# A change to a kernel

A Trainium2 kernel in raw Bass. Each change is traced through the code before it is run; then its result is given, and at the end why.

## The inputs

From the reference program:

~~~python
D_MODEL = 1024
BATCH = 1
SEQ = 128
DEPTH = 2
DEC_BATCH = 1
DEC_SEQ = 512
PAST_LEN = 128
GRID_W = 64
HEAD_DIM = 64
N_GROUPS = 4
GROUP_W = D_MODEL // N_GROUPS
MIX_W = N_GROUPS * GROUP_W
GROUP_HEADS = GROUP_W // HEAD_DIM
CHUNK = 128
NA_KH = 8
NA_KW = 16
NA_QB_W = 16
NA_KB_W = 2 * NA_KW
MLA_Q_RANK = D_MODEL // 4
MLA_KV_RANK = D_MODEL // 8
MLA_NOPE = 64
MLA_ROPE = 32
MLA_V = 64
MLA_SCALE = (MLA_NOPE + MLA_ROPE) ** -0.5
SWA_KV_HEADS = GROUP_HEADS // 2
SWA_GROUP = GROUP_HEADS // SWA_KV_HEADS
SWA_WIN = 128
PEER_HEADS = 8
PEER_N_KEYS = 128
PEER_TOPK = 16
PEER_HALF = 128
N_EXPERTS = PEER_N_KEYS * PEER_N_KEYS
Q_BLOCK = 128
TOKEN_BLOCK = 128
ROPE_BASE = 10000.0
LN_EPS = 1e-5
NEG_INF = -1e30
ALPHA = (2 * DEPTH) ** 0.25
BETA = (8 * DEPTH) ** -0.25
A_COLS = 2 * GROUP_W
B_COLS = 3 * GROUP_W
C_COLS = MLA_Q_RANK + MLA_KV_RANK + MLA_ROPE
D_COLS = (GROUP_HEADS + 2 * SWA_KV_HEADS) * HEAD_DIM
IN_COLS = A_COLS + B_COLS + C_COLS + D_COLS
~~~

The reference program's inputs, by name, type and shape:

~~~text
x_prompt: float32 [1, 128, 1024]
x_sample: float32 [1, 512, 1024]
cache_nat_k: float32 [1, 2, 4, 128, 64]
cache_nat_v: float32 [1, 2, 4, 128, 64]
cache_mla_ckv: float32 [1, 2, 128, 128]
cache_mla_krope: float32 [1, 2, 128, 32]
cache_swa_k: float32 [1, 2, 2, 128, 64]
cache_swa_v: float32 [1, 2, 2, 128, 64]
c: float32 [1, 1024]
c_ctx: float32 [1024]
w_in: float32 [2, 1024, 2208]
w_out: float32 [2, 1024, 1024]
out_norm_g: float32 [2, 1024]
w_ada: float32 [2, 1024, 6144]
b_ada: float32 [2, 6144]
ln1_g: float32 [2, 1024]
ln1_b: float32 [2, 1024]
ln2_g: float32 [2, 1024]
ln2_b: float32 [2, 1024]
a_norm_g: float32 [2, 256]
a_norm_b: float32 [2, 256]
a_w_s: float32 [2, 4, 128, 128]
a_b_s: float32 [2, 4, 128]
nat_rpb: float32 [2, 4, 15, 31]
mla_q_norm_g: float32 [2, 256]
mla_w_uq: float32 [2, 256, 384]
mla_kv_norm_g: float32 [2, 128]
mla_w_ukv: float32 [2, 128, 512]
swa_sinks: float32 [2, 4]
peer_w_q: float32 [2, 1024, 2048]
peer_sub_keys: float32 [2, 2, 128, 128]
peer_u: float32 [2, 16384, 1024]
peer_v: float32 [2, 16384, 1024]
~~~

## The kernel

This version passes the check below. Parts that the changes do not touch are left out, as marked.

~~~python
from contextlib import ExitStack
import numpy as np
import concourse.bass as bass
from concourse import mybir
F32 = mybir.dt.float32
U32 = mybir.dt.uint32
ACT = mybir.ActivationFunctionType
ALU = mybir.AluOpType
AX = mybir.AxisListType.X
ds = bass.ds
P = 128
DEPTH, D = 2, 1024
KD = D // P
SEQ, DEC_SEQ, GRID_W = 128, 512, 64
NLAT = DEC_SEQ // P
NBLK = 1 + NLAT
NSLOT = NBLK + 1
CTX = NSLOT - 1
H, HD, GW = 4, 64, 256
QR, KVR, NOPE, ROPE, VD = 256, 128, 64, 32, 64
CH = NOPE + ROPE
IN_COLS = 2 * GW + 3 * GW + QR + KVR + ROPE + 8 * HD
C_B, C_C, C_D = 2 * GW, 5 * GW, 5 * GW + QR + KVR + ROPE
ROWS = DEC_SEQ // GRID_W
NA_KH, NA_KW = 8, 16
NDR = 2 * NA_KH - 2
RPB_PAD = GRID_W
RPB_ROW = 160
PH, PK, TOPK = 8, 128, 16
# ... lines 30 to 36 left out
MOD = 6 * KD
ADA_PIECES = 6 * D // 512
# ... lines 39 to 42 left out
W_COLS = W_IN
PIECE = 512
WP = KD * PIECE
# ... lines 46 to 68 left out
    def __init__(self, layer, block, first, heads, begin=False, end=False, ended=None):
        self.layer, self.block, self.first, self.heads = layer, block, first, heads
# ... lines 71 to 81 left out
        self.before = block * PH + first + layer * (NBLK * PH)
# ... lines 83 to 86 left out
def build(nc, a):
    es = ExitStack()
    with es:
# ... lines 90 to 92 left out
        def sem(name):
            s = es.enter_context(nc.semaphore(name))
            sems.append(s)
            return s
        x_dram = nc.dram_tensor("x_state", [NBLK, P, D], F32).ap()
# ... lines 98 to 101 left out
        toep_dram = nc.dram_tensor("bias_rows", [DEPTH, P, H * NDR * GRID_W], F32).ap()
        gate_dram = nc.dram_tensor("gate_state", [NBLK, P, NSEL], F32).ap()
        W = sb("W", [P, W_COLS])
        ktB = sb("ktB", [P, 2, NSLOT * P])
        ktC = sb("ktC", [CH, H, NSLOT * P])
        ktD = sb("ktD", [P, NSLOT * P])
        vB = sb("vB", [P, NSLOT, GW])
        vC = sb("vC", [P, NSLOT, GW])
        vD = sb("vD", [P, NSLOT, 2 * HD])
        toep = sb("toep", [P, H, ROWS * GRID_W])
        band = sb("band", [P, NLAT * P])
        ident = sb("ident", [P, P])
        iota16 = sb("iota16", [P, TOPK], U32)
        aux = sb("aux", [P, 5 * D])
        big = sb("big", [P, 3 * 2 * (NLAT + 1) * P + 32])
        hT = sb("hT", [P, KD, P])
        xs = sb("xs", [P, D])
        condT = sb("condT", [P, KD, 2])
        condS = sb("condS", [P, KD, 2])
        modr = sb("modr", [2 * MOD, P])
        modb = sb("modb", [P, 2, MOD])
        sinks = sb("sinks", [P, H])
        a_b = sb("a_b", [P, H])
        neg_half = sb("neg_half", [P, 4])
# ... lines 126 to 134 left out
        x2e = sb("x2e", [P, D])
# ... lines 136 to 147 left out
        bc = aux[:, 0:3 * D].rearrange("p (a n) -> p a n", a=3)
        xa = aux[:, 3 * D:4 * D]
        ob = aux[:, 4 * D:5 * D]
        ended_tiles = [xa, bc[:, 0, :], bc[:, 1, :], bc[:, 2, :]]
        w_in = [W[:, c * WP:c * WP + KD * min(PIECE, IN_COLS - c * PIECE)].rearrange("p (k n) -> p k n", k=KD)
                for c in range(IN_PIECES)]
        at = [0]
        def part(n):
            v = aux[:, at[0]:at[0] + n]
# ... lines 157 to 160 left out
        w_ukv = part(H * (NOPE + VD)).rearrange("p (h n) -> p h n", h=H)
        a_wT = part(H * P).rearrange("p (h n) -> p h n", h=H)
        a_g, a_bb = part(GW), part(GW)
        mq_g, mkv_g = part(QR), part(KVR)
        rope_t = part(ROPE_COLS)
        gz = part(2 * GW)
        vn = part(GW)
# ... lines 168 to 173 left out
        z = big[:, 0:IN_COLS]
        spill = big[:, IN_COLS:IN_COLS + SP_COLS]
        qc = big[:, IN_COLS + SP_COLS:IN_COLS + SP_COLS + H * CH]
        ropeB = xs[:, 0:6 * HD]
        zr = xs[:, 6 * HD:12 * HD]
        hflat = hT[:, :, :].rearrange("p k n -> p (k n)")
        IN_ORDER = [2, 3, 4, 0, 1]
        KEYS = (NLAT + 1) * P
        qT = xs[:, 0:SP_A]
        qTC = xs[0:CH, SP_A:SP_A + H * P]
        sS = big[:, 0:2 * KEYS].rearrange("p (a n) -> p a n", a=2)
        pr = big[:, 2 * KEYS:4 * KEYS].rearrange("p (a n) -> p a n", a=2)
        prT = big[:, 4 * KEYS:6 * KEYS].rearrange("p (a n) -> p a n", a=2)
        w_out = W[:, 0:KD * D].rearrange("p (k n) -> p k n", k=KD)
        og_bc = W[:, Q_PIECES * WP:Q_PIECES * WP + D]
        sc2_bc = toep[:, 0:2, :].rearrange("p h n -> p (h n)")
        sh2_bc = toep[:, 2:4, :].rearrange("p h n -> p (h n)")
        RC = 2 * PH * P
        w_q = [W[:, c * WP:(c + 1) * WP].rearrange("p (k n) -> p k n", k=KD) for c in range(Q_PIECES)]
        Q_KEPT = 2
        Q_ORDER = list(range(Q_PIECES - Q_KEPT, Q_PIECES)) + list(range(Q_PIECES - Q_KEPT))
        assert (Q_PIECES - Q_KEPT) * WP >= KD * D and Q_PIECES * WP + D <= W_COLS
        rt = W[:, 0:4 * RC].rearrange("p (a n) -> p a n", a=4)
# ... lines 197 to 203 left out
        sv = big[:, 0:256].rearrange("p (g k) -> p g k", k=TOPK)
        si = big[:, 256:512].bitcast(U32).rearrange("p (g k) -> p g k", k=TOPK)
        sif = big[:, 512:768].rearrange("p (g k) -> p g k", k=TOPK)
        fv = big[:, 768:896].rearrange("p (h k) -> p h k", k=TOPK)
        fi = big[:, 896:1024].bitcast(U32).rearrange("p (h k) -> p h k", k=TOPK)
        fpart = big[:, 1024:1280].bitcast(U32).rearrange("p (a s) -> p a s", a=2)
        id_rc = big[:, 1280:1536].rearrange("p (a s) -> p a s", a=2)
        eidf = big[:, 1536:1664]
        fe = big[:, 1664:1792].rearrange("p (h k) -> p h k", k=TOPK)
        ps = es.enter_context(nc.psum_tensor("ps", [P, 8 * 512], F32))
        def bank(i, n=512, parts=P):
            return ps[0:parts, i * 512:i * 512 + n]
        acc_ps = ps[:, 6 * 512:8 * 512]
        x2_ps = ps[:, 4 * 512:6 * 512]
        loaded = sem("loaded")
        loaded2 = sem("loaded2")
        x_loaded = sem("x_loaded")
        stored = sem("stored")
        x2_stored = sem("x2_stored")
# ... lines 223 to 234 stand in the diff
        kv_ctx = sem("kv_ctx")
        kv_sb = sem("kv_sb")
        xT_done = sem("xT_done")
        hT_sb = sem("hT_sb")
        z_done = sem("z_done")
        gelu_done = sem("gelu_done")
        z_act = sem("z_act")
        z_dve = sem("z_dve")
# ... lines 243 to 291 left out
        end_in = sem("end_in")
        end_chain = sem("end_chain")
        end_var = sem("end_var")
        end_rstd = sem("end_rstd")
        end_done = sem("end_done")
        end_stored = sem("end_stored")
        all_sems = range(sems[0].num, sems[-1].num + 1)
# ... lines 299 to 304 stand in the diff
            n = [0]
            def link(ins):
                n[0] += 1
                ins.then_inc(s, 1)
                eng.wait_ge(s, n[0])
            return link
        def row(ap):
            return ap.broadcast_to([P, ap.shape[-1]])
        def mod_row(L, s, m):
            return row(mod_dram[L, s:s + 1, m * KD:(m + 1) * KD, :].rearrange("b c n -> b (c n)"))
        def of_block(ap, b):
            return ap[ds(b, 1), :, :].rearrange("b p n -> (b p) n")
        def layer_norm(link, dve, x, g, b_, out, stats, agg, var, rs, var_sem, pow_sem, pow_n):
# ... lines 318 to 324 left out
            return dve.tensor_tensor(out, x, b_, ALU.add)
        def experts_sync(sp, E):
            if E is not None and E.begin:
                sp.dma_start(eid_e[:, :], of_block(eid_dram, E.block)).then_inc(ids_in, 16)
                if E.ended is not None:
                    last_sum_in(sp, E.layer, E.ended, ended_tiles)
                sp.dma_start(x2e[:, :], of_block(x2_dram, E.block)).then_inc(e_in, 16)
                sp.dma_start(gates_e[:, :], of_block(gate_dram, E.block)).then_inc(e_in, 16)
        def last_sum_in(sp, layer, block, tiles):
            s = 0 if isinstance(block, int) and block == 0 else 1
            sp.dma_start(tiles[0], of_block(x_dram, block)).then_inc(end_in, 16)
# ... lines 336 to 338 left out
        def last_sum(dve, tiles):
            link = chain(dve, end_chain)
            link(dve.tensor_tensor(acc[:, :], acc[:, :], acc_ps, ALU.add))
            dve.wait_ge(end_in, 64)
            link(dve.tensor_tensor(acc[:, :], acc[:, :], tiles[1], ALU.mult))
            link(dve.scalar_tensor_tensor(acc[:, :], tiles[0], ALPHA, acc[:, :], ALU.mult, ALU.add))
            layer_norm(link, dve, acc[:, :], tiles[2], tiles[3], tiles[0], st12e, mve, vee[:, :], rstde[:, :],
                       end_var, end_rstd, 1).then_inc(end_done, 1)
        def last_sum_rstd(pool):
            pool.wait_ge(end_var, 1)
            pool.tensor_tensor(rstde[:, :], vee[:, :], neg_half[:, 0:1], ALU.pow).then_inc(end_rstd, 1)
        def experts_sync_ended(sp, E):
            if E is not None and E.ended is not None:
                sp.wait_ge(end_done, 1)
                sp.dma_start(of_block(x_dram, E.ended), ended_tiles[0]).then_inc(end_stored, 16)
        def experts_gpsimd_ended(pool, E):
            if E is not None and E.ended is not None:
                last_sum_rstd(pool)
        def experts_vector_ended(dve, E):
            if E is not None and E.begin:
                if E.ended is not None:
# ... lines 360 to 362 left out
        def experts_sync_end(sp, E):
            if E is None:
                return
            if E.end:
# ... lines 367 to 371 left out
                sp.dma_start(of_block(x_dram, E.block), tiles[0]).then_inc(end_stored, 16)
            if E.end or E.ended is not None:
                sp.wait_ge(end_stored, 16)
        def experts_gpsimd(pool, E):
            if E is None:
# ... lines 377 to 380 left out
            def gather_until(n):
                while at[0] < min(n, len(E.order)):
                    r = at[0]
                    kind, h, k = E.order[r]
                    if kind == "u" and k == 0:
                        pool.tensor_copy(eid_s[:, h % 4, :], eid_e[:, ds((E.first + h) * TOPK, TOPK)]).then_inc(ids_staged, 1)
# ... lines 387 to 405 left out
        def experts_x2_to_psum(act, E):
            if E is not None:
                if E.begin:
                    act.wait_ge(e_in, 32)
                act.copy(x2_ps, x2e[:, :]).then_inc(x2_copied, 1)
        def experts_scalar(act, E):
            if E is None:
                return lambda share: None
            at = [0, 0]
            def rows(share):
                while at[0] < E.target(share):
# ... lines 417 to 423 left out
                    if on_pe(kind, k):
# ... lines 425 to 428 left out
                        act.activation(diag[:, n % DIAGS, :], ident[:, :], ACT.Copy, scale=wsel[:, h % 2, k:k + 1]).then_inc(diag_done, 1)
# ... lines 430 to 432 left out
        def experts_tensor(pe, E):
            if E is None:
                return lambda share: None
            at = [0, E.begin]
            def rows(share):
                while at[0] < E.target(share):
                    r = at[0]
                    kind, h, k = E.order[r]
                    if on_pe(kind, k):
                        if at[1]:
                            at[1] = False
                            pe.wait_ge(acc_zero, 1)
                            for c in range(2):
                                zeroed = pe.matmul(acc_ps[:, c * 512:(c + 1) * 512], ident[:, :], acc[:, c * 512:(c + 1) * 512],
# ... lines 447 to 456 left out
        def experts_vector(dve, E, in_psum=False):
            if E is None:
                return lambda share: None, lambda: None
            at = [0, E.begin]
            x2 = x2_ps if in_psum else x2e[:, :]
            def rows(share):
                while at[0] < E.target(share):
# ... lines 464 to 469 left out
                    if kind == "v" and k == 0:
# ... lines 471 to 473 left out
                        dve.tensor_tensor(wsel[:, h % 2, :], gel[:, h % 2, :], gates_e[:, ds((E.first + h) * TOPK, TOPK)], ALU.mult).then_inc(w_ready, 1)
                        dve.wait_ge(w_ready, h + 1)
                    if not on_pe(kind, k):
                        dve.wait_ge(gath[r % RING], E.landed(r))
                        if kind == "u":
                            if k == 0 and h >= 2:
                                dve.wait_ge(gelu_sel, h - 1)
                            dve.tensor_tensor_reduce(out=ring[:, r % RING, :], in0=ring[:, r % RING, :], in1=x2, scale=1.0, scalar=0.0,
                                                     op0=ALU.mult, op1=ALU.add, accum_out=dots[:, h % 2, k:k + 1]).then_inc(used_dve, 1)
                        else:
# ... lines 484 to 488 left out
                            dve.scalar_tensor_tensor(acc[:, :], ring[:, r % RING, :], wsel[:, h % 2, k:k + 1], acc[:, :],
                                                     ALU.mult, ALU.add).then_inc(used_dve, 1)
                    at[0] += 1
            def finish():
                rows(256)
                if E.end:
                    dve.wait_ge(used_dve, E.by_dve[-1])
                    dve.wait_ge(used_pe, E.by_pe[-1])
                    last_sum(dve, [ring[:, i, :] for i in range(4)])
            return rows, finish
# ... lines 499 to 523 stand in the diff
                        first = ((l * H + h) * (2 * NA_KH - 1) + 1 - half) * RPB_ROW + RPB_PAD + NA_KW - 1
                        pool.dma_start(toep_dram[l, half * GRID_W:(half + 1) * GRID_W, h * NDR * GRID_W:(h + 1) * NDR * GRID_W]
# ... lines 526 to 550 stand in the diff
            with nc.Block() as block:
                @block.sync
                def _(sp):
                    experts_sync(sp, E)
                    if first:
# ... lines 556 to 564 stand in the diff
                    sp.dma_start(ckvT_c, a["ckvT"][L, :, :]).then_inc(loaded2, 16)
                    sp.dma_start(ktB[:, :, c0:c1], a["natkT"][L, :, :, :]).then_inc(cache_in, 16)
                    sp.dma_start(vB[:, CTX, :], a["natv"][L, :, :]).then_inc(cache_in, 16)
                    sp.dma_start(ktD[:, c0:c1], a["swakT"][L, :, :]).then_inc(cache_in, 16)
                    sp.dma_start(vD[:, CTX, :], a["swav"][L, :, :]).then_inc(cache_in, 16)
                    sp.dma_start(sinks[:, :], row(a["sinks"][L:L + 1, :])).then_inc(cache_in, 16)
                    sp.dma_start(a_b[:, :], a["a_bT"][L, :, :]).then_inc(cache_in, 16)
# ... lines 572 to 600 stand in the diff
                        pe.wait_ge(piece_in[c % NB], 32 * (c // NB + 1))
                        if c >= NB:
                            pe.wait_ge(row_sb, c - NB + 1)
# ... lines 604 to 614 stand in the diff
                    rows = experts_scalar(act, E)
                    if first:
                        start_scalar(act)
                    for c in range(ADA_PIECES):
                        rows((c + 1) * SHARE)
                    rows(256)
                @block.gpsimd
# ... lines 622 to 629 stand in the diff
                @block.vector
# ... lines 631 to 678 stand in the diff
                        sp.dma_start(a["o_nat_v"][0, L, :, :, :].rearrange("h t d -> t h d"),
                                     z[:, C_B + 2 * GW:C_B + 3 * GW].rearrange("p (h d) -> p h d", h=H)).then_inc(stored, 16)
                        sp.wait_ge(z_act, 1)
                        sp.dma_start(a["o_krope"][0, L, :, :], z[:, C_C + QR + KVR:C_D]).then_inc(stored, 16)
                        sp.wait_ge(z_dve, 2)
                        sp.dma_start(a["o_swa_k"][0, L, :, :, :].rearrange("h t d -> t h d"),
                                     z[:, C_D + GW:C_D + GW + 2 * HD].rearrange("p (h d) -> p h d", h=2)).then_inc(stored, 16)
                        sp.dma_start(a["o_swa_v"][0, L, :, :, :].rearrange("h t d -> t h d"),
                                     z[:, C_D + GW + 2 * HD:IN_COLS].rearrange("p (h d) -> p h d", h=2)).then_inc(stored, 16)
                        sp.wait_ge(latent_n, 2)
                        sp.dma_start(a["o_ckv"][0, L, :, :], ckvn).then_inc(stored, 16)
                        sp.wait_ge(z_act, 2)
                        sp.dma_start(a["o_nat_k"][0, L, :, :, :].rearrange("h t d -> t h d"),
                                     z[:, C_B + GW:C_B + 2 * GW].rearrange("p (h d) -> p h d", h=H)).then_inc(stored, 16)
                        n_out = 6
                    sp.wait_ge(spilled, 4)
                    sp.dma_start(spill_dram[ds(b, 1), :, 0:SP_C].rearrange("b p n -> (b p) n"), spill[:, 0:SP_C]).then_inc(stored, 16)
                    sp.dma_start(spill_dram[ds(b, 1), 0:CH, SP_C:SP_COLS].rearrange("b p n -> (b p) n"), spill[0:CH, SP_C:SP_COLS]).then_inc(stored, 16)
                    experts_sync_end(sp, E)
                    sp.wait_ge(stored, 16 * (n_out + 2))
                @block.tensor
                def _(pe):
                    rows = experts_tensor(pe, E)
                    pe.wait_ge(x_loaded, 16)
                    for k in range(KD):
                        last = pe.transpose(ps[:, 4 * 512 + k * P:4 * 512 + (k + 1) * P], xs[:, k * P:(k + 1) * P], ident[:, :])
                    last.then_inc(xT_done, 1)
                    pe.wait_ge(hT_sb, 1)
# ... lines 707 to 713 stand in the diff
                        last.then_inc(z_done, 1)
                        rows(16 + 32 * (i + 1))
                        if i == 3:
                            pe.wait_ge(latent_n, 2)
                            pe.wait_ge(rope_done, 1)
                            for k in range(2):
                                pe.transpose(bank(5)[:, k * P:(k + 1) * P], cqn[:, k * P:(k + 1) * P], ident[:, :])
                            pe.transpose(bank(5)[:, 2 * P:3 * P], ckvn, ident[:, :])
                            pe.transpose(bank(5, parts=CH)[:, 3 * P:4 * P], kr, ident[:, :]).then_inc(latent_T, 1)
                    if weights:
                        pe.wait_ge(loaded, 16 * 7)
# ... lines 725 to 729 left out
                    for h in range(H):
                        pe.matmul(bank(3, parts=NOPE)[:, h * P:(h + 1) * P], w_ukv[:, h, 0:NOPE], ckvT, start=True, stop=True)
                    pe.matmul(bank(4, GW).rearrange("p (h n) -> p h n", h=H), ckvT, w_ukv[:, :, NOPE:NOPE + VD],
                              start=True, stop=True).then_inc(up_done, 1)
                    pe.wait_ge(rope_done, 2)
                    for g in range(3):
                        last = pe.transpose(bank(5)[:, g * P:(g + 1) * P], zr[:, g * P:(g + 1) * P], ident[:, :])
                    last.then_inc(qkD_T, 1)
                    pe.wait_ge(vn_done, 1)
                    for h in range(H):
                        last = pe.matmul(bank(0, GW)[:, h * HD:(h + 1) * HD], a_wT[:, h, :], vn[:, h * HD:(h + 1) * HD], start=True, stop=True)
                    last.then_inc(mix_done, 1)
                    pe.wait_ge(z_act, 2)
                    for g in range(4):
                        last = pe.transpose(bank(1)[:, g * P:(g + 1) * P], z[:, C_B + g * P:C_B + (g + 1) * P], ident[:, :])
# ... lines 745 to 748 left out
                    for h in range(H):
                        last = pe.transpose(bank(0, parts=CH)[:, h * P:(h + 1) * P], qc[:, h * CH:(h + 1) * CH], ident[:, :])
# ... lines 751 to 753 left out
                def _(act):
# ... lines 755 to 765 left out
                    act.copy(ktC[0:NOPE, :, slot], bank(3, parts=NOPE).rearrange("p (h n) -> p h n", h=H))
                    act.copy(vC[:, ds(b, 1), :], bank(4, GW).unsqueeze(1))
# ... lines 768 to 775 left out
                    act.copy(spill[0:CH, SP_C:SP_COLS], bank(0, parts=CH)).then_inc(spilled, 1)
                    rows(256)
                @block.gpsimd
                def _(pool):
                    link = chain(pool, pool_chain)
                    rows, finish = experts_gpsimd(pool, E)
                    def rope(out, src, nh, stride, half, first, tabs):
# ... lines 783 to 787 left out
                        cos = rope_t[:, tabs:tabs + w].unsqueeze(1).broadcast_to([P, nh, w])
                        sin = rope_t[:, tabs + w:tabs + 2 * w].unsqueeze(1)
                        pool.tensor_tensor(u4, s4[:, :, first:first + w], cos, ALU.mult)
                        pool.tensor_tensor(t4[:, :, 0:half], s4[:, :, first + half:first + w],
                                           sin[:, :, 0:half].broadcast_to([P, nh, half]), ALU.mult)
                        link(pool.tensor_tensor(t4[:, :, half:w], s4[:, :, first:first + half],
                                                sin[:, :, half:w].broadcast_to([P, nh, half]), ALU.mult))
                        return pool.tensor_tensor(o4[:, :, first:first + w], u4, t4, ALU.add)
                    rows(96)
                    pool.wait_ge(var_done, 1)
                    pool.tensor_tensor(rstd[:, 1:3], ve[:, 1:3], neg_half[:, 0:2], ALU.pow).then_inc(rstd_done, 1)
                    pool.wait_ge(xT_done, 1)
                    pool.wait_ge(z_act, 1)
                    pool.wait_ge(loaded2, 16)
                    rope(kr[:, NOPE:CH], z[:, C_C + QR + KVR:C_D], 1, CH, ROPE // 2, 0, 0).then_inc(rope_done, 1)
# ... lines 803 to 808 left out
                    pool.tensor_tensor(rstd[:, 0:1], ve[:, 0:1], neg_half[:, 0:1], ALU.pow).then_inc(rstd_done, 1)
                    rows(176)
                    pool.wait_ge(up_sb, 1)
                    rope(qc, qc, H, CH, ROPE // 2, NOPE, 0).then_inc(qc_roped, 1)
                    finish()
                @block.vector
                def _(dve):
# ... lines 816 to 818 left out
                    if weights:
                        link(dve.memset(kr[:, 0:NOPE], 0.0))
# ... lines 821 to 831 left out
                    link(dve.tensor_tensor_reduce(out=cqn, in0=z[:, C_C:C_C + QR], in1=z[:, C_C:C_C + QR], scale=1.0, scalar=0.0,
                                                  op0=ALU.mult, op1=ALU.add, accum_out=small[:, 1:2]))
                    link(dve.tensor_tensor_reduce(out=ckvn, in0=z[:, C_C + QR:C_C + QR + KVR], in1=z[:, C_C + QR:C_C + QR + KVR],
                                                  scale=1.0, scalar=0.0, op0=ALU.mult, op1=ALU.add, accum_out=small[:, 2:3]))
                    dve.tensor_scalar(ve[:, 1:2], small[:, 1:2], 1.0 / QR, EPS, ALU.mult, ALU.add)
                    dve.tensor_scalar(ve[:, 2:3], small[:, 2:3], 1.0 / KVR, EPS, ALU.mult, ALU.add).then_inc(var_done, 1)
                    dve.tensor_copy(vB[:, ds(b, 1), :], z[:, C_B + 2 * GW:C_B + 3 * GW].unsqueeze(1))
                    dve.wait_ge(z_done, 3)
                    dve.tensor_copy(z[:, 2048:IN_COLS], bank(4, IN_COLS - 2048)).then_inc(z_dve, 1)
                    if weights:
                        dve.wait_ge(loaded, 16 * 7)
# ... lines 843 to 846 left out
                    dve.tensor_copy(vD[:, ds(b, 1), :], z[:, C_D + GW + 2 * HD:IN_COLS].unsqueeze(1))
                    rows(144)
                    dve.wait_ge(gelu_done, 1)
                    link(dve.bn_stats(st12[:, 0, :], gz[:, GW:2 * GW]))
# ... lines 851 to 855 left out
                    dve.tensor_copy(ktC[NOPE:CH, :, slot], bank(5)[NOPE:CH, 3 * P:4 * P].unsqueeze(1).broadcast_to([ROPE, H, P])).then_inc(latent_sb, 1)
                    dve.wait_ge(rstd_done, 2)
                    link(dve.tensor_scalar(vn, gz[:, GW:2 * GW], mv[:, 0:1], rstd[:, 0:1], ALU.subtract, ALU.mult))
                    link(dve.tensor_tensor(vn, vn, a_g, ALU.mult))
                    dve.tensor_tensor(vn, vn, a_bb, ALU.add).then_inc(vn_done, 1)
# ... lines 861 to 864 left out
                    for h in range(H):
                        last = dve.scalar_tensor_tensor(spill[:, SP_A + h * HD:SP_A + (h + 1) * HD], bank(0, GW)[:, h * HD:(h + 1) * HD],
                                                        a_b[:, h:h + 1], gz[:, h * HD:(h + 1) * HD], ALU.add, ALU.mult)
# ... lines 868 to 873 left out
        def step_attend_route(L, b, context, weights, E):
            nk = 1 if context else NLAT + 1
            k0 = 0 if context else 1
            sm = 0 if context else 1
# ... lines 878 to 880 left out
            HEAD_SHARE, tail, q_share, route_share = SHARES[E.heads if E is not None else PH]
# ... lines 882 to 888 left out
            def operands(i):
                g, h = divmod(i, H)
                if g == 1:
                    return qTC[:, h * P:(h + 1) * P], ktC[:, h, :]
# ... lines 893 to 897 left out
            def values(i, s):
# ... lines 899 to 901 left out
                return (vB, vC)[g][:, s, h * HD:(h + 1) * HD]
# ... lines 903 to 908 left out
            with nc.Block() as block:
                @block.sync
                def _(sp):
                    experts_sync(sp, E)
                    def lay(dst, src, s):
                        sp.dma_start(dst, src).then_inc(s, 16)
                    lay(qT, spill_dram[ds(b, 1), :, 0:SP_A].rearrange("b p n -> (b p) n"), loaded)
                    lay(qTC, spill_dram[ds(b, 1), 0:CH, SP_C:SP_COLS].rearrange("b p n -> (b p) n"), loaded)
                    if not context:
                        lay(toep[:, :, :], toep_dram[L, :, :].rearrange("p (h n) -> p h n", h=H)[:, :, ds((2 * NLAT - 2 * b) * GRID_W, lat)], x_loaded)
                        lay(band[:, :], a["c_band"][:, ds(NLAT * P - b * P, lat)], x_loaded)
                    lay(ob[:, 0:GW], spill_dram[ds(b, 1), :, SP_A:SP_C].rearrange("b p n -> (b p) n"), loaded2)
                    lay(W[:, 0:KD * D], a["w_out"][L, :, :], loaded2)
                    experts_sync_ended(sp, E)
                    lay(og_bc, row(a["out_g"][L:L + 1, :]), loaded2)
                    lay(bc[:, 0, :], mod_row(L, sm, 2), loaded2)
                    lay(bc[:, 1, :], row(a["ln1_g"][L:L + 1, :]), loaded2)
                    lay(bc[:, 2, :], row(a["ln1_b"][L:L + 1, :]), loaded2)
                    if weights:
                        for i, c in enumerate(Q_ORDER[:Q_KEPT]):
                            lay(W[:, c * WP:(c + 1) * WP], a["w_q"][L, c, :, :], piece_in[i])
                    sp.wait_ge(negmax, H)
# ... lines 931 to 937 stand in the diff
                    sp.dma_start(of_block(x2_dram, b), ob[:, :]).then_inc(stored, 16)
                    for i, c in enumerate(Q_ORDER[Q_KEPT:]):
                        lay(W[:, c * WP:(c + 1) * WP], a["w_q"][L, c, :, :], piece_in[Q_KEPT + i])
                    lay(skT, a["skT"][L, :, :, :], piece_in[Q_PIECES])
                    sp.wait_ge(route_done, 2)
                    sp.dma_start(of_block(eid_dram, b), eid[:, :]).then_inc(stored, 16)
                    sp.dma_start(of_block(gate_dram, b), gates[:, :]).then_inc(stored, 16)
                    experts_sync_end(sp, E)
                    sp.wait_ge(stored, 64)
                @block.tensor
                def _(pe):
                    rows = experts_tensor(pe, E)
                    def score(i):
# ... lines 951 to 954 left out
                        if nk > 1:
                            pe.matmul(near(i, lat), q, k[:, k0 * P:k0 * P + lat], start=True, stop=True)
                            pe.matmul(far(i, 0), q, k[:, CTX * P:(CTX + 1) * P], start=True, stop=True).then_inc(s_done, 1)
                        else:
                            pe.matmul(far(i, 0), q, k[:, 0:P], start=True, stop=True).then_inc(s_done, 1)
                    pe.wait_ge(loaded, 32)
                    score(0)
                    for i in range(NH):
# ... lines 963 to 968 left out
                        for s in range(nk):
                            into = far(i, 1) if s == nk - 1 else near(i, lat)[:, s * P:(s + 1) * P]
                            last = pe.transpose(into, pr[:, i % 2, s * P:(s + 1) * P], ident[:, :])
# ... lines 972 to 980 left out
                    for k in range(KD):
                        last = pe.transpose(ps[:, k * P:(k + 1) * P], ob[:, k * P:(k + 1) * P], ident[:, :])
# ... lines 983 to 993 left out
                    for k in range(KD):
                        last = pe.transpose(ps[:, k * P:(k + 1) * P], ob[:, k * P:(k + 1) * P], ident[:, :])
                    last.then_inc(x2T_done, 1)
                    pe.wait_ge(x2T_sb, 1)
                    for i, c in enumerate(Q_ORDER):
                        if weights or i >= Q_KEPT:
# ... lines 1000 to 1022 left out
                def _(act):
                    rows = experts_scalar(act, E)
                    experts_x2_to_psum(act, E)
                    for i in range(NH):
# ... lines 1027 to 1035 left out
                        if g == 2:
                            act.activation(small[:, 32 + h:33 + h], sinks[:, h:h + 1], ACT.Exp, bias=small[:, 16 + i:17 + i]).then_inc(sink_done, 1)
                        if plain and nk > 1:
                            act.activation(pr[:, i % 2, 0:lat], near(i, lat), ACT.Exp, bias=small[:, 16 + i:17 + i], scale=sc,
                                           accum_out=small[:, 32 + h:33 + h])
                        act.activation(into, src, ACT.Exp, bias=small[:, 16 + i:17 + i], scale=sc,
# ... lines 1042 to 1062 left out
                        act.wait_ge(sc_done, i + 1)
                        act.copy(scores[:, 4 * c:4 * c + 4, :], bank(i % 2).rearrange("p (g n) -> p g n", n=PK)).then_inc(sc_sb, 1)
                    for i in range(4, 12):
                        rows(ROUTE[i])
                        if i == 10:
                            act.wait_ge(cent_done, 1)
                            act.activation(fe, fe, ACT.Exp).then_inc(expf_done, 1)
                    rows(256)
# ... lines 1071 to 1076 stand in the diff
                            experts_gpsimd_ended(pool, E)
                        rows(i * HEAD_SHARE)
                    rows(A_END)
                    pool.wait_ge(var_done, 1)
                    pool.tensor_tensor(rstd[:, :], ve[:, :], neg_half[:, :], ALU.pow).then_inc(rstd_done, 1)
                    rows(TAIL[0])
                    rows(TAIL[2])
                    pool.wait_ge(var_done, 2)
# ... lines 1085 to 1090 stand in the diff
                    link = chain(dve, dve_chain)
                    rows, finish_experts = experts_vector(dve, E, in_psum=True)
                    def negate_max(i):
                        g, h = divmod(i, H)
                        mx, nm = small[:, i:i + 1], small[:, 16 + i:17 + i]
                        dve.wait_ge(s_done, i + 1)
                        plain = nk == 1 or g == 1
                        sc = MLA_SCALE if g == 1 else SCALE
                        if not plain:
                            if i >= 2:
                                dve.wait_ge(exp_done, i - 1)
                            bias = toep[:, h, :] if g == 0 else band[:, :]
                            dve.scalar_tensor_tensor(sS[:, i % 2, 0:lat], near(i, lat), sc, bias, ALU.mult, ALU.add)
# ... lines 1104 to 1116 left out
                    def finish(i):
# ... lines 1118 to 1122 left out
                        if g == 2 or g == 1 and nk > 1:
                            link(dve.tensor_tensor(l, l, small[:, 32 + h:33 + h], ALU.add))
                        link(dve.reciprocal(small[:, 48 + i:49 + i], l))
                        dve.wait_ge(pv_done, i + 1)
                        dve.tensor_scalar_mul(ob[:, GW + i * HD:GW + (i + 1) * HD], out_of(i), small[:, 48 + i:49 + i]).then_inc(pv_used, 1)
                    if not context:
                        dve.wait_ge(x_loaded, 32)
# ... lines 1130 to 1140 left out
                    dve.wait_ge(loaded2, 16 * 9)
                    if E is not None and E.ended is not None:
                        dve.wait_ge(end_stored, 16)
                    for g in range(4):
                        o = ob[:, g * GW:(g + 1) * GW]
                        last = dve.tensor_tensor_reduce(out=xa[:, g * GW:(g + 1) * GW], in0=o, in1=o, scale=1.0, scalar=0.0,
                                                        op0=ALU.mult, op1=ALU.add, accum_out=small[:, g:g + 1])
                    link(last)
                    dve.tensor_scalar(ve[:, :], small[:, 0:4], 1.0 / GW, EPS, ALU.mult, ALU.add).then_inc(var_done, 1)
                    dve.wait_ge(rstd_done, 1)
                    for g in range(4):
                        o = ob[:, g * GW:(g + 1) * GW]
                        last = dve.scalar_tensor_tensor(o, o, rstd[:, g:g + 1], og_bc[:, g * GW:(g + 1) * GW], ALU.mult, ALU.mult)
# ... lines 1154 to 1158 left out
                    link(dve.scalar_tensor_tensor(xa, xs[:, :], ALPHA, xa, ALU.mult, ALU.add))
                    rows(TAIL[2])
                    layer_norm(link, dve, xa, bc[:, 1, :], bc[:, 2, :], xs[:, :], st12, mv, ve[:, 0:1], rstd[:, 0:1],
                               var_done, rstd_done, 2).then_inc(xnew_done, 1)
                    dve.wait_ge(xnew_done, 1)
                    link(dve.tensor_tensor(ob, xs[:, :], sc2_bc, ALU.mult))
                    dve.tensor_tensor(ob, ob, sh2_bc, ALU.add).then_inc(x2_done, 1)
# ... lines 1166 to 1191 left out
                    link(dve.tensor_tensor(cand.rearrange("p h (i j) -> p h i j", i=TOPK),
                                           sv2[:, :, 0, :].unsqueeze(3).broadcast_to([P, PH, TOPK, TOPK]),
                                           sv2[:, :, 1, :].unsqueeze(2).broadcast_to([P, PH, TOPK, TOPK]), ALU.add))
                    top16(fv, fi, cand, cand2, PH, ROUTE[7:10])
                    dve.tensor_tensor(fe, fv, fv[:, :, 0:1].broadcast_to([P, PH, TOPK]), ALU.subtract).then_inc(cent_done, 1)
# ... lines 1197 to 1210 left out
                    dve.tensor_scalar(eid[:, :], eidf, first_row[:, 0:1], None, ALU.add).then_inc(route_done, 1)
# ... lines 1212 to 1214 left out
                    dve.tensor_tensor(gates[:, :].rearrange("p (h k) -> p h k", h=PH), fe,
                                      small[:, 8:8 + PH].unsqueeze(2).broadcast_to([P, PH, TOPK]), ALU.mult).then_inc(route_done, 1)
# ... lines 1217 to 1244 left out
        def step_last_sum(L, b):
            tiles = ended_tiles
            with nc.Block() as block:
                @block.sync
                def _(sp):
                    last_sum_in(sp, L, b, tiles)
                    sp.wait_ge(end_done, 1)
                    sp.dma_start(of_block(x_dram, b), tiles[0]).then_inc(end_stored, 16)
# ... lines 1253 to 1261 left out
        step_modulation(0, None, first=True)
        step_input(0, 0, True, True, None)
        step_attend_route(0, 0, True, True, None)
        for L in range(DEPTH):
# ... lines 1266 to 1279 left out
        with nc.Block() as block:
            @block.sync
            def _(sp):
                sp.dma_start(a["o_y_prompt"].rearrange("a t d -> (a t) d"), x_dram[0, :, :]).then_inc(stored, 16)
                sp.dma_start(a["o_y_sample"].rearrange("a t d -> (a t) d"), x_dram[1:NBLK, :, :].rearrange("b p n -> (b p) n")).then_inc(stored, 16)
                sp.wait_ge(stored, 32)
def _constants():
# ... lines 1287 to 1293 left out
    c["c_iota"] = np.tile(np.arange(TOPK, dtype=np.uint32), (P, 1))
# ... lines 1295 to 1311 left out
    L = DEPTH
# ... lines 1313 to 1365 left out
~~~

## The check

Each version is built for the chip and then run in the instruction-level simulator with its race detector on. The run must end, and the outputs must be finite and agree with the reference within bounds. A version can fail by a data race, a semaphore race, a deadlock, NaN or inf, wrong values, a read of memory that it has not written, or a refusal by the build. The simulator fills memory that was never written with NaN and refuses most reads of bytes that still belong to an earlier tile. The race detector takes semaphore waits and drains, with what follows from them, as order. Queue order serves between TensorE's matmuls and transposes, except in the row-tile case below; on another engine it does not order a compute instruction's write after an earlier compute instruction's read, whatever the distance. It also counts as data races, when nothing orders them, two engines on one PSUM bank and 32-partition quadrant, reads included; two matmuls from different row tiles of one tiling mode into one bank and quadrant; and two Pool instructions in which different Q7 cores both read or both write the same 16 partitions, the cores being counted from each operand's start partition. A wait on an engine's compute instruction covers its earlier compute instructions. Most reads of SBUF or PSUM bytes last written under another tensor's name are refused, padding included.

## Change 1, to the kernel above

~~~diff
--- before.py
+++ after.py
@@ -223,12 +223,13 @@
         piece_in = [sem(f"piece_in{i}") for i in range(5)]
         cache_in = sem("cache_in")
         pieces_used = sem("pieces_used")
-        rows_out = sem("rows_out")
+        rows_out = [sem(f"rows_out{i}") for i in range(4)]
         row_sb = sem("row_sb")
         modr_in = sem("modr_in")
         dve_chain = sem("dve_chain")
         pool_chain = sem("pool_chain")
         const_done = sem("const_done")
+        const_in = sem("const_in")
         cond_in = sem("cond_in")
         cond_done = sem("cond_done")
         modT_done = sem("modT_done")
@@ -299,6 +300,7 @@
         assert [s.num for s in sems] == list(all_sems)
         bias_stored = es.enter_context(nc.semaphore("bias_stored"))
         gath = [es.enter_context(nc.semaphore(f"gathered{i}")) for i in range(RING)]
+        x_in = [a["x0"], x_dram]
         def end_step():
             nc.all_engine_barrier(sems_to_clear=all_sems)
         def chain(eng, s):
@@ -499,25 +501,14 @@
         TOEP = H * NDR * GRID_W
         ring_flat = ring[:, :, :].rearrange("p r n -> p (r n)")
         toepf = [ring_flat[:, l * TOEP:(l + 1) * TOEP] for l in range(DEPTH)]
-        natmask = aux[:, 0:GRID_W]
-        TOEP_IN, TOEP_MASK, TOEP_OUT = 6, 8, 9
+        natmask = x2e[:, 0:GRID_W]
         def start_sync(sp):
             sp.dma_start(condT[:, :, :], a["condT"]).then_inc(cond_in, 16)
-            sp.dma_start(ident[:, :], a["c_ident"]).then_inc(loaded, 16)
+            sp.dma_start(ident[:, :], a["c_ident"]).then_inc(cond_in, 16)
         def start_sync_more(sp):
-            sp.dma_start(iota16[:, :], a["c_iota"]).then_inc(loaded, 16)
-            sp.dma_start(natmask, a["c_natmask"]).then_inc(loaded, 16)
-            sp.dma_start(x_dram, a["x0"]).then_inc(stored, 16)
-        def start_sync_piece(sp, c):
-            if c == TOEP_IN:
-                sp.wait_ge(bias_stored, 16 * DEPTH * H * 2)
-                for l in range(DEPTH):
-                    sp.dma_start(toepf[l], toep_dram[l, :, :]).then_inc(loaded, 16)
-            if c == TOEP_OUT:
-                sp.wait_ge(const_done, DEPTH)
-                for l in range(DEPTH):
-                    sp.dma_start(toep_dram[l, :, :], toepf[l]).then_inc(stored, 16)
-        def start_gpsimd(pool):
+            sp.dma_start(iota16[:, :], a["c_iota"]).then_inc(cache_in, 16)
+        def bias_rows_gpsimd(pool):
+            pool.dma_start(natmask, a["c_natmask"]).then_inc(const_in, 16)
             for l in range(DEPTH):
                 for h in range(H):
                     for half in range(2):
@@ -526,25 +517,26 @@
                                        .rearrange("p (r c) -> r p c", c=GRID_W),
                                        bass.AP(a["rpb"].tensor, first, [[RPB_ROW, NDR], [-1, GRID_W], [1, GRID_W]])).then_inc(bias_stored, 16)
             pool.wait_ge(bias_stored, 16 * DEPTH * H * 2)
-        def start_vector_piece(dve, c):
-            if c == 0:
-                dve.memset(neg_half[:, :], -0.5)
-            if c == TOEP_MASK:
-                dve.wait_ge(loaded, 16 * (3 + DEPTH))
-                for l in range(DEPTH):
-                    t = toepf[l].rearrange("p (r c) -> p r c", c=GRID_W)
-                    dve.tensor_tensor(t, t, natmask.unsqueeze(1).broadcast_to([P, H * NDR, GRID_W]), ALU.add).then_inc(const_done, 1)
+            for l in range(DEPTH):
+                pool.dma_start(toepf[l], toep_dram[l, :, :]).then_inc(const_in, 16)
+            pool.wait_ge(const_in, 16 * (1 + DEPTH))
+            for l in range(DEPTH):
+                t = toepf[l].rearrange("p (r c) -> p r c", c=GRID_W)
+                pool.tensor_tensor(t, t, natmask.unsqueeze(1).broadcast_to([P, H * NDR, GRID_W]), ALU.add).then_inc(const_done, 1)
+            pool.wait_ge(const_done, DEPTH)
+            for l in range(DEPTH):
+                pool.dma_start(toep_dram[l, :, :], toepf[l]).then_inc(bias_stored, 16)
         def start_scalar(act):
-            act.wait_ge(cond_in, 16)
+            act.wait_ge(cond_in, 32)
             act.activation(condS[:, :, :], condT[:, :, :], ACT.Silu).then_inc(cond_done, 1)
         def step_modulation(L, E, first=False):
-            NB = 3
+            NB = 4
             ada = W[:, 0:NB * WP].rearrange("p (r k n) -> p r k n", r=NB, k=KD)
             w_kv = W[:, NB * WP:NB * WP + H * P].rearrange("p (h n) -> p h n", h=H)
             ckvT_c = W[:, NB * WP + H * P:NB * WP + (H + 1) * P]
-            o = NB * WP + (H + 1) * P
-            brow = W[0:2, o:o + NB * PIECE].rearrange("p (r n) -> p r n", r=NB)
-            mrow = W[0:2, o + NB * PIECE:o + 2 * NB * PIECE].rearrange("p (r n) -> p r n", r=NB)
+            brow = toep[0:2, :, :].rearrange("p h n -> p (h n)")[:, 0:NB * PIECE].rearrange("p (r n) -> p r n", r=NB)
+            mrow = big[0:2, 0:NB * PIECE].rearrange("p (r n) -> p r n", r=NB)
+            KV_AT = 6
             c0, c1 = CTX * P, (CTX + 1) * P
             SHARE = 240 // ADA_PIECES
             flat = mod_dram[L, :, :, :].rearrange("s m n -> s (m n)")
@@ -556,9 +548,11 @@
                         start_sync(sp)
                     def piece(c):
                         sp.dma_start(ada[:, c % NB, :, :].rearrange("p k n -> p (k n)"), a["w_ada"][L, c, :, :]).then_inc(piece_in[c % NB], 16)
+                    def bias(c):
                         sp.dma_start(brow[:, c % NB, :], a["b_ada"][L:L + 1, c * PIECE:(c + 1) * PIECE].broadcast_to([2, PIECE])).then_inc(piece_in[c % NB], 16)
                     for c in range(NB):
                         piece(c)
+                        bias(c)
                     if first:
                         start_sync_more(sp)
                     sp.dma_start(w_kv, a["w_ukv"][L, :, :].rearrange("p (h n) -> p h n", h=H)).then_inc(loaded2, 16)
@@ -572,29 +566,34 @@
                     sp.dma_start(first_row[:, :], row(a["c_first"][L:L + 1, :])).then_inc(cache_in, 16)
                     for h in range(H):
                         sp.dma_start(ktC[NOPE:CH, h, c0:c1], a["kropeT"][L, :, :]).then_inc(cache_in, 16)
-                    experts_sync_ended(sp, E)
                     for c in range(ADA_PIECES):
-                        if first:
-                            start_sync_piece(sp, c)
+                        sp.wait_ge(pieces_used, c + 1)
+                        if c + NB < ADA_PIECES:
+                            piece(c + NB)
+                        else:
+                            i = c % NB
+                            sp.dma_start(w_in[i].rearrange("p k n -> p (k n)"), a[f"w_in{i}"][L, :, :]).then_inc(loaded, 16)
                         sp.wait_ge(row_sb, c + 1)
-                        sp.dma_start(flat[:, c * PIECE:(c + 1) * PIECE], mrow[:, c % NB, :]).then_inc(rows_out, 16)
+                        sp.dma_start(flat[:, c * PIECE:(c + 1) * PIECE], mrow[:, c % NB, :]).then_inc(rows_out[c % NB], 16)
                         if c + NB < ADA_PIECES:
-                            sp.wait_ge(rows_out, 16 * (c + 1))
-                            piece(c + NB)
-                    sp.wait_ge(rows_out, 16 * ADA_PIECES)
+                            bias(c + NB)
+                        if c == 1:
+                            experts_sync_ended(sp, E)
+                    for i in range(NB):
+                        sp.wait_ge(rows_out[i], 16 * (ADA_PIECES // NB))
                     sp.dma_start(modr[:, :], mod_dram[L, :, :, :].rearrange("s m n -> (s m) n")).then_inc(modr_in, 16)
-                    sp.wait_ge(cache_in, 16 * (7 + H))
-                    if first:
-                        sp.wait_ge(stored, 16 * (1 + DEPTH))
+                    sp.wait_ge(cache_in, 16 * (7 + H + first))
+                    sp.wait_ge(loaded, 16 * NB)
                     experts_sync_end(sp, E)
                 @block.tensor
                 def _(pe):
                     rows = experts_tensor(pe, E)
-                    pe.wait_ge(loaded2, 32)
-                    for h in range(H):
-                        pe.matmul(bank(3, parts=NOPE)[:, h * P:(h + 1) * P], w_kv[:, h, 0:NOPE], ckvT_c, start=True, stop=True)
-                    pe.matmul(bank(4, GW).rearrange("p (h n) -> p h n", h=H), ckvT_c, w_kv[:, :, NOPE:NOPE + VD],
-                              start=True, stop=True).then_inc(kv_ctx, 1)
+                    def context_kv():
+                        pe.wait_ge(loaded2, 32)
+                        for h in range(H):
+                            pe.matmul(bank(4, parts=NOPE)[:, h * P:(h + 1) * P], w_kv[:, h, 0:NOPE], ckvT_c, start=True, stop=True)
+                        pe.matmul(bank(5, GW).rearrange("p (h n) -> p h n", h=H), ckvT_c, w_kv[:, :, NOPE:NOPE + VD],
+                                  start=True, stop=True).then_inc(kv_ctx, 1)
                     if first:
                         pe.wait_ge(cond_done, 1)
                     for c in range(ADA_PIECES):
@@ -604,11 +603,11 @@
                         for k in range(KD):
                             last = pe.matmul(bank(c % NB, parts=2), condS[:, k, :], ada[:, c % NB, k, :], start=(k == 0), stop=(k == KD - 1))
                         last.then_inc(pieces_used, 1)
+                        if c == KV_AT:
+                            context_kv()
                         rows((c + 1) * SHARE)
-                    if first:
-                        pe.wait_ge(loaded, 16 * (3 + DEPTH))
                     pe.wait_ge(modr_in, 16)
-                    pe.transpose(bank(5, 2 * MOD), modr[:, :], ident[0:2 * MOD, 0:2 * MOD]).then_inc(modT_done, 1)
+                    pe.transpose(bank(4, 2 * MOD), modr[:, :], ident[0:2 * MOD, 0:2 * MOD]).then_inc(modT_done, 1)
                     rows(256)
                 @block.scalar
                 def _(act):
@@ -622,8 +621,6 @@
                 def _(pool):
                     rows, finish = experts_gpsimd(pool, E)
                     experts_gpsimd_ended(pool, E)
-                    if first:
-                        start_gpsimd(pool)
                     for c in range(ADA_PIECES):
                         rows((c + 1) * SHARE)
                     finish()
@@ -631,48 +628,49 @@
                 def _(dve):
                     link = chain(dve, dve_chain)
                     rows, finish = experts_vector(dve, E)
-                    dve.wait_ge(kv_ctx, 1)
-                    dve.tensor_copy(ktC[0:NOPE, :, c0:c1], bank(3, parts=NOPE).rearrange("p (h n) -> p h n", h=H))
-                    dve.tensor_copy(vC[:, CTX, :], bank(4, GW))
                     experts_vector_ended(dve, E)
+                    if first:
+                        dve.memset(neg_half[:, :], -0.5)
                     for c in range(ADA_PIECES):
-                        if first:
-                            start_vector_piece(dve, c)
                         dve.wait_ge(pieces_used, c + 1)
                         if c >= NB:
-                            dve.wait_ge(rows_out, 16 * (c - NB + 1))
+                            dve.wait_ge(rows_out[c % NB], 16 * (c // NB))
                         ins = dve.tensor_tensor(mrow[:, c % NB, :], bank(c % NB, parts=2), brow[:, c % NB, :], ALU.add)
                         if c * PIECE // D in (1, 4):
                             link(ins)
                             ins = dve.tensor_scalar_add(mrow[:, c % NB, :], mrow[:, c % NB, :], 1.0)
                         ins.then_inc(row_sb, 1)
+                        if c == KV_AT:
+                            dve.wait_ge(kv_ctx, 1)
+                            dve.tensor_copy(ktC[0:NOPE, :, c0:c1], bank(4, parts=NOPE).rearrange("p (h n) -> p h n", h=H))
+                            dve.tensor_copy(vC[:, CTX, :], bank(5, GW))
                         rows((c + 1) * SHARE)
                     dve.wait_ge(modT_done, 1)
-                    dve.tensor_copy(modb[:, :, :].rearrange("p s m -> p (s m)"), bank(5, 2 * MOD))
+                    dve.tensor_copy(modb[:, :, :].rearrange("p s m -> p (s m)"), bank(4, 2 * MOD))
                     finish()
             end_step()
         def step_input(L, b, context, weights, E):
             slot = ds(b * P, P)
             s = 0 if context else 1
+            in_place = range(4) if context else ()
             with nc.Block() as block:
                 @block.sync
                 def _(sp):
                     experts_sync(sp, E)
-                    sp.dma_start(xs[:, :], of_block(x_dram, b)).then_inc(x_loaded, 16)
+                    sp.dma_start(xs[:, :], of_block(x_in[L], b)).then_inc(x_loaded, 16)
                     sp.dma_start(rope_t, a["c_rope"][:, ds(b, 1), :].rearrange("p b n -> p (b n)")).then_inc(loaded2, 16)
                     if weights:
                         def piece(c):
                             sp.dma_start(w_in[c].rearrange("p k n -> p (k n)"), a[f"w_in{c}"][L, :, :]).then_inc(piece_in[c], 16)
-                        for c in IN_ORDER[:2]:
-                            piece(c)
+                        for c in IN_ORDER:
+                            if c not in in_place:
+                                piece(c)
                         for dst, src in ((w_uq, a["w_uq"][L, :, :].rearrange("p (k n) -> p k n", k=2)),
                                          (w_ukv, a["w_ukv"][L, :, :].rearrange("p (h n) -> p h n", h=H)),
                                          (a_wT, a["a_wT"][L, :, :, :]),
                                          (a_g, row(a["a_g"][L:L + 1, :])), (a_bb, row(a["a_bb"][L:L + 1, :])),
                                          (mq_g, row(a["mq_g"][L:L + 1, :])), (mkv_g, row(a["mkv_g"][L:L + 1, :]))):
                             sp.dma_start(dst, src).then_inc(loaded, 16)
-                        for c in IN_ORDER[2:]:
-                            piece(c)
                     n_out = 0
                     if context:
                         sp.wait_ge(z_dve, 1)
@@ -707,7 +705,7 @@
                     rows(16)
                     for i, c in enumerate(IN_ORDER):
                         n = min(PIECE, IN_COLS - c * PIECE)
-                        if weights:
+                        if weights and c not in in_place:
                             pe.wait_ge(piece_in[c], 16)
                         for k in range(KD):
                             last = pe.matmul(bank(c, n), hT[:, k, :], w_in[c][:, k, :], start=(k == 0), stop=(k == KD - 1))
@@ -931,7 +929,7 @@
                     lay(sh2_bc, mod_row(L, sm, 3), loaded2)
                     lay(sc2_bc, mod_row(L, sm, 4), loaded2)
                     sp.wait_ge(s_done, NH)
-                    lay(xs[:, :], of_block(x_dram, b), loaded2)
+                    lay(xs[:, :], of_block(x_in[L], b), loaded2)
                     sp.wait_ge(xnew_done, 1)
                     sp.dma_start(of_block(x_dram, b), xs[:, :]).then_inc(stored, 16)
                     sp.wait_ge(x2_done, 1)
@@ -1071,6 +1069,8 @@
                 @block.gpsimd
                 def _(pool):
                     rows, finish = experts_gpsimd(pool, E)
+                    if E is None:
+                        bias_rows_gpsimd(pool)
                     for i in range(NH):
                         if i == 1:
                             rows(HEAD_MID)
@@ -1085,6 +1085,8 @@
                     pool.tensor_tensor(rstd[:, 0:1], ve[:, 0:1], neg_half[:, 0:1], ALU.pow).then_inc(rstd_done, 1)
                     for i in range(12):
                         rows(ROUTE[i])
+                    if E is None:
+                        pool.wait_ge(bias_stored, 16 * (DEPTH * H * 2 + DEPTH))
                     finish()
                 @block.vector
                 def _(dve):
~~~

### Trace

1. The diff, hunk by hunk.
 - Semaphores: `rows_out` becomes four, and `const_in` is new.
 - `x_in = [a["x0"], x_dram]` is added.
 - `natmask` moves from `aux` to `x2e[:, 0:64]`. The `start_*_piece` helpers go, `ident` counts on `cond_in`, and `iota16` on `cache_in`.
 - `bias_rows_gpsimd` does gather, load, mask and store on Pool, using `ring`, `toep_dram`, `const_in`, `const_done` and `bias_stored`.
 - Modulation: `NB` goes 3 to 4, `brow` moves to `toep`, and `mrow` to `big`. The context K/V goes to banks 4 and 5 at c == 6, and the modulation transpose to bank 4.
 - Modulation SP loop: `piece` and `bias` are split, w_in pieces 0..3 are prefetched under `loaded`, and `experts_sync_ended` moves to c == 1.
 - DVE: `experts_vector_ended` comes first, and `neg_half` is set there.
 - `step_input`: reads `x_in[L]`, and skips loads and waits for pieces 0..3 when context.
 - `step_attend_route`: reads `x_in[L]`, and Pool runs the bias work when `E is None`.

2. Semaphore allocation. The new names are made by `sem(...)` between `sems[0]` and `sems[-1]`, so the contiguity assertion still holds and `all_sems` clears them at each step. `bias_stored` lies outside that range and is never cleared, so its counts must be absolute; step 9 checks that. The left-out lines hide the total; growth is five.

3. Space and shapes. `WP` = 8·512 = 4096, so `ada` is W[0:16384], `w_kv` 16384..16896 and `ckvT_c` ends at 17024. `IN_COLS` is 2208, and `w_in[4]` is W[16384:17664], a slice the passing code already takes, so 17024 is in bounds. `brow` needs 2048 columns and `toep` has 4·8·64 = 2048 exactly. `mrow` needs 2048 of `big`'s 3872. The DVE add has one PSUM operand and two SBUF operands at partition 0, and 4-byte writes to SBUF. All are legal.

4. Modulation pieces, `ADA_PIECES` = 12.
 - c=0: SP waits `pieces_used` 1, loads piece 4 into slot 0, waits `row_sb` 1, stores `mrow` slot 0 on `rows_out[0]`, then loads bias 4.
 - PE at c=4 waits `piece_in[0]` 64, which needs both second-round DMAs, and `row_sb` 1. Could piece 4's increments satisfy the first-round wait of 32? PE passed that wait before matmul 0, whose completion released piece 4. No.
 - DVE at c=4 waits `rows_out[0]` ≥ 16·1; at c=11, `rows_out[3]` ≥ 32. The next store on a slot is issued only after the `row_sb` that follows this wait, so one DMA per semaphore is in flight.
 - End: each slot reaches 48 = 16·(12//4), which SP waits for before reading `mod_dram`.

5. Is `brow` overwritten under a reader? For c=2,3,8,9 the first add is linked on `dve_chain` before the in-place +1, and `row_sb` follows. Bias c+4 is issued after `sp.wait_ge(row_sb, c + 1)`, which covers the reader.

6. Prefetch. At c=8..11, i = 0..3; w_in[i] fills W[i·4096:(i+1)·4096], the same bytes as ada slot i. SP has waited `pieces_used` c+1, so matmul c is complete on slot i. `sp.wait_ge(loaded, 16 * NB)` is 64, four DMAs. Do other DMAs also count on `loaded` here? `ident` and `iota16` have moved away, and the masked loads now use `const_in`; none remain. Full completion precedes the step barrier.

7. Banks. Pieces use 0..3, K/V 4 and 5, and the expert accumulator 6 and 7. `x2_ps` occupies 4 and 5, but modulation's `experts_vector(dve, E)` keeps `in_psum=False`, and its ACT block has no `experts_x2_to_psum`. Does the final transpose into bank 4 meet DVE's K/V copy? The copy sits before `row_sb` 8 in DVE order; `row_sb` 12 leads to `rows_out`, then `modr_in`, then PE. A wait on DVE covers its earlier instructions, so the order holds.

8. Start-up waits and deadlock.
 - `cond_in` reaches 32 for `condT` and `ident`; ACT waits 32, and PE's `cond_done` therefore covers `ident` for the last transpose.
 - `cache_in`: seven DMAs, four kropeT and iota16 give 12 = 7 + 4 + 1 when first, 11 otherwise.
 - `experts_sync_ended` at c == 1 blocks SP on `end_done`. DVE raises it before its loop, needing `end_in` (issued at SP's start) and Pool's `last_sum_rstd`, which is Pool's early work. Neither needs SP's c ≥ 1.
 - At c=6 PE raises `pieces_used` 7, then `kv_ctx`, before its expert rows; `loaded2` 32 comes from SP's preamble. DVE waits in the same order. No cycle.

9. Bias rows on Pool, in the first attend step.
 - There are 16 gathers, so 256 on `bias_stored`, waited before the two loads. `const_in` is 16·3 with `natmask`, waited in full, so partial counts cannot pass early.
 - The two in-place adds start at partition 0 in every operand, so each Q7 core keeps its own 16 partitions. They use SBUF only, as Pool must.
 - `pool.wait_ge(const_done, DEPTH)` orders the adds before the stores. The stores bring `bias_stored` to 288 = 16·(16+2), waited before Pool leaves the block. The absolute count matches if this runs once.
 - Does any route or expert code use `ring` or `x2e` meanwhile? With `E` None every expert helper returns a no-op. Later attend steps run expert work on `ring` and `x2e` beside routing, so routing's own data cannot sit there.
 - Outside `bias_rows_gpsimd`, `toep_dram` is read only under `if not context`; this call has context True. Consumers come after the barrier.
 - The Trainium skill's page on DMA engines says only the full increment means the data has landed; every wait here uses the full total.
 - The calls in the left-out main loop are unseen; a second `E is None` attend call is not shown.

10. `x_dram` without its initial copy. Layer 0 reads x from `a["x0"]`, the same source with the same indexing. `last_sum_in` reads `x_dram` of a block, which the attend step wrote by `sp.dma_start(of_block(x_dram, b), xs[:, :])`, waited via `stored` 64. Layer 1 reads `x_dram` after layer 0 wrote its blocks. No unwritten DRAM read appears.

11. `step_input`. With context, pieces 0..3 were left in W by modulation and piece 4 is loaded and waited on `piece_in[4]`. Without context all five are loaded, with their waits when `weights`. The first call follows modulation directly: `step_modulation(0, None, first=True)` then `step_input(0, 0, True, True, None)`. Piece 4 overwrites `w_kv` and `ckvT_c` only after the barrier. Layer 1's call order is left out; the `weights` loading scheme fits a context input right after modulation, but that line is not visible.

12. Other moved buffers. `big` and `toep` are rewritten by later steps under the same names before use: z in `step_input`, and the toep DMA in each non-context attend. The unfinished expert work in layer 1's modulation uses `aux`, `x2e`, `ring` and `acc`, not these. `neg_half` is set before any Pool use in later steps, with a barrier between.

13. Weighing. No fault was reached. The riskiest new access is the prefetch of w_in over live ada slots, with its unwaited use in the next step. It closes by `sp.wait_ge(pieces_used, c + 1)` at one end and `sp.wait_ge(loaded, 16 * NB)` before the barrier at the other. The residual risk is in the left-out main loop. The forecast is that the version passes.

Verdict before the run: it passes the check (chance of passing: 84 in 100).

### Result

The version passed the check. It also gave the right result on a Trainium2 chip.

## Why change 1 passed

A near version failed with a semaphore race:

~~~text
SemaphoreRace: DVE (I-286) waits for semaphore $112 rows_out >= 16, which can be met by SP (I-79) (incremented it to 16) and also by SP (I-94) (incremented it to 64): on hardware the wait may pass after either.
~~~

From that version to this one:

~~~diff
--- before.py
+++ after.py
@@ -224,5 +224,5 @@
         cache_in = sem("cache_in")
         pieces_used = sem("pieces_used")
-        rows_out = sem("rows_out")
+        rows_out = [sem(f"rows_out{i}") for i in range(4)]
         row_sb = sem("row_sb")
         modr_in = sem("modr_in")
@@ -575,10 +575,11 @@
                             sp.dma_start(w_in[i].rearrange("p k n -> p (k n)"), a[f"w_in{i}"][L, :, :]).then_inc(loaded, 16)
                         sp.wait_ge(row_sb, c + 1)
-                        sp.dma_start(flat[:, c * PIECE:(c + 1) * PIECE], mrow[:, c % NB, :]).then_inc(rows_out, 16)
+                        sp.dma_start(flat[:, c * PIECE:(c + 1) * PIECE], mrow[:, c % NB, :]).then_inc(rows_out[c % NB], 16)
                         if c + NB < ADA_PIECES:
                             bias(c + NB)
                         if c == 1:
                             experts_sync_ended(sp, E)
-                    sp.wait_ge(rows_out, 16 * ADA_PIECES)
+                    for i in range(NB):
+                        sp.wait_ge(rows_out[i], 16 * (ADA_PIECES // NB))
                     sp.dma_start(modr[:, :], mod_dram[L, :, :, :].rearrange("s m n -> (s m) n")).then_inc(modr_in, 16)
                     sp.wait_ge(cache_in, 16 * (7 + H + first))
@@ -634,5 +635,5 @@
                         dve.wait_ge(pieces_used, c + 1)
                         if c >= NB:
-                            dve.wait_ge(rows_out, 16 * (c - NB + 1))
+                            dve.wait_ge(rows_out[c % NB], 16 * (c // NB))
                         ins = dve.tensor_tensor(mrow[:, c % NB, :], bank(c % NB, parts=2), brow[:, c % NB, :], ALU.add)
                         if c * PIECE // D in (1, 4):
~~~

The easiest place to break was the reuse of an `mrow` slot. SP no longer waits for each store before it loads another piece, so at c=4 the stores of rows 0 to 3 can all be in flight when DVE is about to rewrite slot 0.

In the near version all of them counted on one `rows_out`, and DVE waited `16 * (c - NB + 1)`, which is 16 at c=4. The message says that this wait can be met by I-79 (to 16) and also by I-94 (to 64). These are likely the stores of rows 0 and 3, since four stores make 64.

The rule comes from the message and from the Trainium skill's page on DMA engines: increments from several DMAs in flight can fill a count before the intended one has landed, so each in-flight slot gets its own semaphore, unless the increments that the wait does not count are ordered after the wait or after those that it counts.

This version stores with `.then_inc(rows_out[c % NB], 16)` and waits `dve.wait_ge(rows_out[c % NB], 16 * (c // NB))`. The next store on a slot follows `sp.wait_ge(row_sb, c + 1)`, which DVE raises only after that wait, so one store per semaphore is in flight. SP finally waits 48 on each.

In the kernel before the change, `sp.wait_ge(rows_out, 16 * (c + 1))` before `piece(c + NB)` protected the single semaphore.

The trace in hindsight. The forecast was right. Step 4 decided it: it saw that the next store on a slot follows the `row_sb` after DVE's wait, "so one DMA per semaphore is in flight".

Step 2 is false in "growth is five": `rows_out` goes from one to four, which adds three, and `const_in` adds one, so the growth is four. The counts 48, 64, 12, 256 and 288 recompute as written.

The forecast's ranking put the w_in prefetch first; the near run shows the store semaphore was the point that broke.

Steps 8, 9, 10 and 11 lean on left-out lines, chiefly the main loop and the body of `experts_vector_ended`. The passing run settles those doubts for the checker, and the chip gave the right result.

To carry over. When a change removes the wait that kept one DMA in flight on a semaphore, check every intermediate count waited on that semaphore. Either give each buffer slot its own, or show that each increment the wait does not count is ordered after the wait or after the increments that it counts.
